# A change to a kernel

A Trainium2 kernel in raw Bass. Each change is traced through the code before it is run; then its result is given, and at the end why.

## The inputs

From the reference program:

~~~python
D_MODEL = 1024
BATCH = 1
SEQ = 256
DEPTH = 4
N_MIXERS = 3
N_A = (DEPTH + 2) // 3
N_B = (DEPTH + 1) // 3
N_C = DEPTH // 3
EPS = 1e-6
GM_CHUNK = 128
GM_GROUPS = 8
GM_INNER = 2 * D_MODEL
GM_GROUP_DIM = GM_INNER // GM_GROUPS
MLA_HEADS = 8
MLA_Q_RANK = D_MODEL // 4
MLA_KV_RANK = D_MODEL // 8
MLA_NOPE = 128
MLA_ROPE = 64
MLA_V = 128
ROPE_THETA = 10000.0
ATTN_BLOCK = 128
HG_HEADS = 8
HG_DK = 128
HG_DV = D_MODEL // HG_HEADS
HG_CHUNK = 64
FF_DIM = 2816
CONV_W = 3
DEPTH_2 = 2
D_MIX = D_MODEL
GROUP_DIM = 64
W_A = D_MIX // 4
W_SSD = D_MIX // 2
W_CONF = D_MIX - W_A - W_SSD
A_CONV = 3
SSD_HEAD_DIM = 64
SSD_HEADS = W_SSD // SSD_HEAD_DIM
SSD_GROUPS = 2
SSD_STATE = 128
SSD_CONV = 4
SSD_CHUNK = 128
SSD_XBC = W_SSD + 2 * SSD_GROUPS * SSD_STATE
CONF_KERNEL = 31
IN_COLS = 3 * W_A + W_SSD + SSD_XBC + SSD_HEADS + 2 * W_CONF
D_FF = ((8 * D_MODEL // 3 + 127) // 128) * 128
N_EXPERTS = 8
TOP_K = 2
D_FF_EXPERT = 7 * D_MODEL // 2
MOE_BLOCK = 128
EPS_2 = 1e-5
def setup_inputs(seed=0):
    out = dict(first_inputs(seed))
    for name, value in second_inputs(seed + 1).items():
        if name != "x":
            out[name + "_2"] = value
    return out
def setup_inputs(seed=0):
    import zlib
    import numpy as np
    out = dict(_drawn_inputs(seed))
    spreads = {}
    factors = {'conf_ln_g_2': 3.507,
     'conf_ln_b_2': 4.223,
     'norm_final_2': 8.125,
     'mla_q_norm_g': 3.006,
     'ssd_norm_w_2': 3.172,
     'norm_ffn_2': 2.934}
    for name, (base, spread) in spreads.items():
        noise = np.random.default_rng([zlib.crc32(name.encode()), seed]).standard_normal(out[name].shape)
        drawn = base * np.exp(spread * noise) if base else spread * noise
        out[name] = __import__('jax').numpy.asarray(drawn.astype(out[name].dtype))
    for name, factor in factors.items():
        out[name] = (out[name] * factor).astype(out[name].dtype)
    return out
~~~

## The kernel

This version passes the check below. Parts that the changes do not touch are left out, as marked.

~~~python
from contextlib import ExitStack
import concourse.bass as bass
from concourse import mybir
import numpy as np
F32 = mybir.dt.float32
I32 = mybir.dt.int32
ALU = mybir.AluOpType
ACT = mybir.ActivationFunctionType
AX_X = mybir.AxisListType.X
P = 128
TOK = 256
D = 1024
KD = D // P
# ... lines 14 to 32 left out
GROUPS = [(0, 1), (3, 2, 4), (5, 6)]
BATCHES = [(1,), (0, 3), (2,), (5,), (4, 6)]
# ... lines 35 to 39 left out
UP_CHUNKS = [(4, 512), (4, 512), (4, 512), (2, 256)]
# ... lines 41 to 53 left out
LAST_BATCH = len(BATCHES) - 1
LEVELS = [128, 64, 32, 16, 8, 4, 2, 1]
NEG = -1e30
RING = 4
SLAB_TILES = 16
ADA_TILES = 6 * D // P
ADA_FIRST = 16
ADA_RING = 4
ADA_DEEP = 8
ADA_MIXER = ADA_TILES // 2
FIRST_PARTS = [(0, 2), (2, 4), (4, 6), (6, 7), (7, 8)]
SLABS = {
    "gm_in": (2 * GM_INNER // 256, 16), "gm_out": (8, 16),
    "mla_a": (2, 16), "mla_qb": (2, 12), "mla_kvb": (1, 16), "mla_o": (4, 16),
    "hg_in": (16, 16), "hg_o": (4, 16), "ff_up": (KF, 16), "ff_down": (9, 16), "ff_last": (4, KF // 2),
    "hy_in": (11, 16), "hy_out": (4, 16), "sw_up": (KF, 16), "sw_down": (9, 16), "sw_last": (4, KF // 2),
}
def expert_order():
    yield 0, 0
    yield 0, 1
    for group in GROUPS:
        for c in range(len(UP_CHUNKS)):
            for r in group:
                if r:
# ... lines 78 to 84 stand in the diff
class ExpertCounts:
    def __init__(self):
        self.slot, self.made, self.parts, self.bank_made, self.needs, self.number = {}, {}, {}, {}, {}, {}
        slot = made = parts = 0
        bank, held, n = {}, {}, 0
        for step in [None] + list(expert_order()) + ["end"]:
            if step not in (None, "end"):
                r, c = step
                self.slot[step] = slot
                slot += DOWN_SLOTS if c == "down" else UP_CHUNKS[c][0]
                if c != "down":
                    self.made[step], self.parts[step] = made, parts
                    self.bank_made[step] = [bank.get(u, 0) for u in range(units_of(r))]
                    for u in range(units_of(r)):
                        made += 1
                        bank[u] = made
                    parts += units_of(r) - 1
            jobs = {None: [("gather", 0)], "end": [("scatter", LAST_BATCH)]}.get(step) or SIDE.get(step, [])
            for kind, which in jobs:
                banks = {"gather": [6, 7][:(units_of(which) + 1) // 2], "flip": [6], "scatter": [7, 6, 7, 6]}[kind]
                for part, b in enumerate(banks):
                    self.number[kind, which, part] = n
                    self.needs[kind, which, part] = held.get(b, 0)
# ... lines 108 to 112 left out
    for kind, i in stages:
# ... lines 114 to 128 left out
STAGES = [("ada", 0), ("gmlp", 0), ("ffn", 0), ("mla", 1), ("ffn", 1), ("hgrn", 2), ("ffn", 2),
          ("gmlp", 3), ("ffn", 3), ("final_1", 0),
          ("hybrid", 0), ("swiglu", 0), ("hybrid", 1), ("moe", 1), ("final_2", 0)]
def column_layout():
    at, n = {}, 0
    for name, cols in [
# ... lines 135 to 139 left out
        ("norm_ffn_2", 2 * KD), ("norm_final_2", KD), ("inv_freq", 1), ("rope_sign", 1),
# ... lines 141 to 191 left out
class Count:
    def __init__(self, sem):
        self.sem = sem
# ... lines 195 to 201 left out
    def wait(self, eng, n=1):
        self.seen[eng] = self.seen.get(eng, 0) + n
        eng.wait_ge(self.sem, self.seen[eng])
    def now(self, eng):
        return self.seen.get(eng, 0)
    def skip(self, eng, n):
        self.seen[eng] = self.seen.get(eng, 0) + n
def build(nc, ins, out, stages=STAGES):
# ... lines 210 to 214 left out
    with ExitStack() as ctx:
        def sb(name, shape, dt=F32):
            return ctx.enter_context(nc.sbuf_tensor(name, shape, dt))
        def sem(name):
            return ctx.enter_context(nc.semaphore(name))
        ring = sb("ring", [P, RING, SLAB_TILES * P])
        X = sb("X", [P, KD, TOK])
        HT = sb("HT", [P, 2 * KD, TOK])
        H, T = HT[:, 0:KD, :], HT[:, KD:2 * KD, :]
        C = sb("C", [P, 4, 2, TOK])
# ... lines 225 to 227 left out
        S = sb("S", [P, 2, TOK])
# ... lines 229 to 255 left out
        def V(name, i=0, n=1):
            return vec[:, COL[name] + i:COL[name] + i + n]
# ... lines 258 to 322 left out
        pair_added = [sem(f"pair_added{b}") for b in range(RING)]
        values_summed = Count(sem("values_summed"))
        put_together = Count(sem("put_together"))
        taps_made = Count(sem("taps_made"))
        part_done = Count(sem("part_done"))
        part_copied = Count(sem("part_copied"))
        conv_step = sem("conv_step")
        plan_ready = sem("plan_ready")
        u_turned = sem("u_turned")
        moe_ready = [sem(f"moe_ready{b}") for b in range(BUFFERS)]
        guest_ready = sem("guest_ready")
        early_ready = sem("early_ready")
        moe_used = sem("moe_used")
        up_done = sem("up_done")
        gate_done = sem("gate_done")
        h_made = sem("h_made")
        h_turned = sem("h_turned")
        side_done = sem("side_done")
        side_taken = sem("side_taken")
        gates_put = sem("gates_put")
        put_done = sem("put_done")
        y_done = sem("y_done")
        y_second = sem("y_second")
# ... lines 346 to 351 stand in the diff
        hg_squared = Count(sem("hg_squared"))
        hg_gated = Count(sem("hg_gated"))
        y_made = Count(sem("y_made"))
        CREDIT = 4
        freed = {"act": CREDIT, "dve": CREDIT}
        def norm_of(kind, i):
            fresh = kind == "final_2" or (kind, i) == ("gmlp", 0)
            if kind == "final_2":
                return fresh, None, COL["norm_final_2"], None, None
            if kind in ("hybrid", "swiglu", "moe"):
                return fresh, None, COL["norm_mix_2" if kind == "hybrid" else "norm_ffn_2"] + i * KD, None, None
            m = i * 48 + (24 if kind == "ffn" else 0)
            return fresh, m, COL["ffn_g" if kind == "ffn" else "mix_g"] + i * KD, m + KD, m + 2 * KD
        def early(kind, i):
            return kind in ("gmlp", "ffn", "mla", "hgrn", "hybrid", "swiglu") and (kind, i) != ("gmlp", 0)
        def run(do):
            for kind, i in stages:
                if kind == "final_1":
                    do["two_norms"]()
                elif kind != "ada" and (kind, i) != ("hybrid", 0):
                    do["norm"](kind, i)
                if not kind.startswith("final"):
                    do[kind](i)
# ... lines 375 to 378 left out
        for tile in range(ADA_FIRST, DEPTH * ADA_TILES):
# ... lines 380 to 388 left out
            ada_loads[ready] = ada_loads.get(ready, 0) + 1
            ada_places[tile] = buf, ready, 16 * ada_loads[ready], ada_users.get(b)
# ... lines 391 to 423 left out
        ring_order = sorted(range(2), key=lambda q: pair_free[q])
        slot_of = [first_slot[:, :], flat_a[:, KE * P:KE * P + SLOT], HT[:, :, :].rearrange("p a t -> p (a t)"),
                   B[:, 48:64, :].rearrange("p a t -> p (a t)"), B[:, 32:48, :].rearrange("p a t -> p (a t)"),
                   ring_flat[:, ring_order[0] * SLOT:(ring_order[0] + 1) * SLOT],
                   ring_flat[:, ring_order[1] * SLOT:(ring_order[1] + 1) * SLOT], UW[:, 0:SLOT]]
        squared = [B[:, 4 + 2 * m:6 + 2 * m, :] if m < 2 else B[:, 24 + 2 * m:26 + 2 * m, :] for m in range(4)]
        gate_buf = [flat_c[:, u * TOK:(u + 1) * TOK] for u in range(4)]
        hidden = [flat_c[:, 4 * TOK + u * TOK:4 * TOK + (u + 1) * TOK] for u in range(4)]
        seven_t = B[:, 32:54, :].rearrange("p a t -> p (a t)").rearrange("p (n k c) -> p n k c", n=4, c=P)
        seven_s, up_s, (up_t,) = [[b.rearrange("p (n k c) -> p n k c", n=4, c=P) for b in bs] for bs in (
            (B[:, 54:62, :].rearrange("p a t -> p (a t)"), flat_c),
            (UW[:, 0:SLAB_TILES * P], UW[:, KD * (TOK + 4):KD * (TOK + 4) + SLAB_TILES * P]),
            (A[:, 22:30, :].rearrange("p a t -> p (a t)"),))]
        up_out = [b.rearrange("p a t -> p (a t)") for b in (B[:, 62:64, :], A[:, 30:32, :])]
        folded = [T[:, 2 * n:2 * n + 2, :].rearrange("p a t -> p (a t)") for n in range(2)]
        gm_t = [B[:, lo:lo + 8, :].rearrange("p a t -> p (a t)").rearrange("p (n k c) -> p n k c", n=4, c=P)
                for lo in (16, 24)]
        gm_s = [b.rearrange("p (n k c) -> p n k c", n=4, c=P) for b in (B[:, 48:56, :].rearrange("p a t -> p (a t)"), flat_c)]
        H4 = H.rearrange("p (k j) (t c) -> p k j t c", j=2, t=2)
        A4 = A[:, 0:KF, :].rearrange("p (k j) (t c) -> p k j t c", j=2, t=2)
        conv = vec[:, COL["ff_conv"]:COL["ff_conv"] + DEPTH * KF * 8]
        conv = conv.rearrange("p (l m h c) -> p l m h c", l=DEPTH, m=KF, h=2, c=4)
        def seven_w(g):
            return ring[:, g % RING, :].rearrange("p (n k c) -> p n k c", n=4, c=P)
        counts = ExpertCounts()
# ... lines 449 to 456 stand in the diff
        spots_of = [base_spots[0:2], base_spots[2:4] + spare[0:1], base_spots, spare[0:2], spare[2:4], base_spots[0:3],
                    [base_spots[3], spare[0]]]
        batch_of = {r: b for b, rounds in enumerate(BATCHES) for r in rounds}
        flip_of = [0, 1, 0, 1, 0]
        def batch_at(r):
            return sum(RANK_UNITS[q] for q in BATCHES[batch_of[r]] if q < r)
        def made_before(r, c):
            if isinstance(r, int):
                return counts.made[r, c]
            return r * (4 * LOOP_UNITS) + (counts.units - RANKS * 4 * LOOP_UNITS + c * LOOP_UNITS)
        def parts_before(r, c):
            if isinstance(r, int):
                return counts.parts[r, c]
            return r * (4 * (LOOP_UNITS - 1)) + (counts.part_count - RANKS * 4 * (LOOP_UNITS - 1) + c * (LOOP_UNITS - 1))
        def slots_before(r, c):
            if isinstance(r, int):
                return counts.slot[r, c]
            return r * SLOTS + (UP_SLOTS if c == "down" else sum(n for n, _ in UP_CHUNKS[:c]))
        guest_parts = {GUESTS[0]: [(0, SLOT // 2, B[:, 24:32, :].rearrange("p a t -> p (a t)")),
                                   (SLOT // 2, 3 * SLOT // 4, B[:, 4:8, :].rearrange("p a t -> p (a t)")),
                                   (3 * SLOT // 4, SLOT, cact[:, :])],
                       GUESTS[1]: [(SLOT // 2, SLOT - 512, flat_a[:, 7 * TOK:13 * TOK])]}
        early_guest = [(0, SLOT // 4, con[:, CONST["mask"]:CONST["mask"] + 8 * P]),
# ... lines 480 to 504 left out
        squares_c = C[:, :, :, :].rearrange("p a b t -> p (a b) t")
        h_total = KD * sum(kind not in ("ada", "final_1", "moe") for kind, _ in stages)
        block = ctx.enter_context(nc.Block())
        def bank_uses(name):
            n = SLABS[name][0]
            who = {"gm_in": "act", "mla_a": "act", "mla_qb": "act", "mla_kvb": "act", "hg_in": "act"}.get(name, "dve")
            banks = {"gm_out": 4, "ff_down": 3, "ff_last": 1, "sw_down": 3, "sw_last": 1, "mla_qb": 6}.get(name, n)
            return banks, who
        before, total = {}, dict(freed)
# ... lines 514 to 528 left out
        def _(sp):
            sp.dma_start(cact[:, :], ins["c_rows"]).then_inc(c_ready, 16)
            sp.dma_start(X[:, :, :], ins["x"]).then_inc(in_ready, 16)
# ... lines 532 to 633 left out
            for r, c in expert_order():
                if r not in chosen:
                    sp.wait_ge(plan_ready, 1)
                    for q in next(group for group in GROUPS if r in group):
# ... lines 638 to 652 left out
        def _(pool):
# ... lines 654 to 659 left out
            for n in range(ADA_FIRST, DEPTH * ADA_TILES):
# ... lines 661 to 670 left out
                elif user is not None:
# ... lines 672 to 678 left out
        def _(pe):
# ... lines 680 to 801 left out
            def gemm_up_folded(i):
                sec = ("ff_up", i)
                g0, frees = first_slab[sec], fold_frees(i)
                for t in range(1, KF):
                    g, bank = g0 + t, ps[fold_banks(t)[0]]
                    slab_wait(g)
                    if t > 3:
                        pe.wait_ge(free_dve, before[sec]["dve"] + max(frees[m] for m in {4: (0,), 5: (1, 2)}.get(t, (t - 3,))))
# ... lines 810 to 850 left out
            def gemm_out(sec, src, tile_wait=None):
                g0 = first_slab[sec]
                for m in range(4):
                    slab_wait(g0 + m)
                    if tile_wait is None and m == 0:
                        banks_back(sec)
                    elif tile_wait is not None:
                        pe.wait_ge(free_act, before[sec]["act"] - 3 + m)
                    for j in range(2):
                        bank = ps[7][:, 0:TOK] if m == 3 and j else ps[m][:, j * TOK:(j + 1) * TOK]
                        for k in range(KD):
                            if tile_wait is not None and m == 0 and j == 0:
# ... lines 863 to 882 left out
            def last_sums(m):
                for k in (2 * m, 2 * m + 1):
                    for t in range(2):
                        last = mm(ps[3][:, t:t + 1], squared[m][:, k % 2, t * P:(t + 1) * P], mean[:, 0:1],
                                  start=k + t == 0, stop=k == KD - 1 and t == 1)
                return last
# ... lines 889 to 895 left out
            def norm(kind, i):
# ... lines 897 to 899 left out
                if early(kind, i):
                    first_product(first_section(kind, i), shift is not None, summed)
# ... lines 902 to 907 left out
                elif kind == "final_2":
# ... lines 909 to 1166 left out
            def hybrid(i):
# ... lines 1168 to 1253 left out
                for n in range(2, 22):
                    half(n // 2, n % 2)
                    for part in behind.get(n, []):
# ... lines 1257 to 1276 left out
            def moe(_):
# ... lines 1278 to 1316 left out
                def gather(r, loop=False):
                    nu = LOOP_UNITS if loop else units_of(r)
                    pe.wait_ge(put_done, r + 1)
                    for half in range((nu + 1) // 2):
                        if loop:
                            pe.wait_ge(side_taken, side_before(r - 1))
                        else:
                            bank_back("gather", r, half)
                        for u in range(2 * half, min(2 * half + 2, nu)):
                            for t in range(2):
                                for g in range(4):
                                    last = mm(ps[6 + half][g * UNIT:(g + 1) * UNIT, (u % 2) * TOK:(u % 2 + 1) * TOK],
                                              place[:, t, u * UNIT:(u + 1) * UNIT], h_tok[:, t, g * TOK:(g + 1) * TOK],
                                              start=(t == 0 and u % 2 == 0),
                                              stop=(t == 1 and (u % 2 == 1 or u == nu - 1)))
                        last.then_inc(side_done, 1)
                def flip(b, r=None):
                    if r is None:
                        pe.wait_ge(gates_put, b + 1)
                        bank_back("flip", b, 0)
                    else:
                        pe.wait_ge(gates_put, r + (len(BATCHES) - RANKS + 1))
                        pe.wait_ge(side_taken, side_before(r) + 1)
                    for t in range(2):
# ... lines 1341 to 1347 stand in the diff
                        pe.wait_ge(side_taken, side_before(r) + 2)
                    for m in range(4):
                        pe.wait_ge(y_done, last_round * 4 + (m + 1))
                        if r is not None:
                            pe.wait_ge(y_second, r * 4 + (m + 1))
                        if r is None:
                            bank_back("scatter", b, m)
                        elif m >= 2:
                            pe.wait_ge(side_taken, side_before(r) + (m + 1))
                        for j in range(2):
                            o = (2 * m + j) * P
# ... lines 1359 to 1370 stand in the diff
                def up(r, c):
                    nu, loop = units_of(r), not isinstance(r, int)
                    hg = gathered[1] if loop else gathered[tokens_of[r]]
                    slots, width = UP_CHUNKS[c]
                    per = KD // slots
                    n = sum(k for k, _ in UP_CHUNKS[:c]) if loop else counts.slot[r, c]
                    for j in range(slots):
                        slot_ready(r, n)
                        slot = slot_of[loop_buffer(n) if loop else turn_of(n) % BUFFERS]
                        for u in range(nu):
                            if not loop and c == 0 and j == 0 and u % 2 == 0:
                                pe.wait_ge(side_taken, counts.number["gather", r, u // 2] + 1)
                            if not loop and (r, c, j, u) == (2, 0, 0, 3):
                                pe.wait_ge(y_done, 4)
                            if j == 0 and loop and c == 0 and u == 0:
                                pe.wait_ge(h_made, made_before(r, 0))
                            elif j == 0 and loop and c:
                                pe.wait_ge(h_made, made_before(r, c - 1) + (u + 1))
                            elif j == 0 and not loop and counts.bank_made[r, c][u]:
                                pe.wait_ge(h_made, counts.bank_made[r, c][u])
                            for i in range(per):
                                k = j * per + i
                                for g in range(4):
                                    o = (4 * i + g) * width
                                    weights = guest(n, o, o + width) if not loop and n in GUESTS else slot[:, o:o + width]
                                    last = mm(ps[u][g * UNIT:(g + 1) * UNIT, 0:width],
                                              hg[:, u * TOK + k * UNIT:u * TOK + (k + 1) * UNIT], weights,
                                              start=(k == 0), stop=(k == KD - 1))
                            if u == nu - 1:
                                last.then_inc(moe_used, 1)
                            elif j == slots - 1:
                                last.then_inc(up_done, 1)
                        n += 1
                        if not loop and j == 1:
                            side((r, c))
                def down(r):
                    nu, loop = units_of(r), not isinstance(r, int)
                    n = UP_SLOTS if loop else counts.slot[r, "down"]
                    bank0 = 4 if loop else y_bank[r]
                    if loop:
                        pe.wait_ge(y_done, r * 4)
                        pe.wait_ge(y_second, r * 4)
                    elif y_bank_free[r]:
                        pe.wait_ge(y_done, 4 * y_bank_free[r])
                    for q in range(DOWN_SLOTS):
                        halves = loop and q == DOWN_SLOTS - 1
                        if not halves:
                            slot_ready(r, n)
                        slot = slot_of[loop_buffer(n) if loop else turn_of(n) % BUFFERS]
                        if q % 2 == 0:
                            pe.wait_ge(h_turned, made_before(r, q // 2) + nu)
                        for i in range(4):
                            if halves and i == 0:
                                pe.wait_ge(half_ready, r * 16 + (16 - 16 * RANKS))
                            elif halves and i == 2:
                                slot_ready(r, n)
                            f = 4 * q + i
                            for pair in range(nu // 2):
                                for g in (0, 2, 1, 3):
                                    last = mm(ps[bank0 + pair][g * UNIT:(g + 1) * UNIT, :], hidden_t(r, f, 2 * pair + g // 2),
                                              slot[:, i * D + g % 2 * 512:i * D + (g % 2 + 1) * 512],
                                              start=(f == 0), stop=(f == KE - 1))
                            for g in range(4 if nu % 2 else 0):
                                last = mm(ps[bank0 + nu // 2][g * UNIT:(g + 1) * UNIT, 0:TOK], hidden_t(r, f, nu - 1),
                                          slot[:, i * D + g * TOK:i * D + (g + 1) * TOK],
                                          start=(f == 0), stop=(f == KE - 1))
                        last.then_inc(moe_used, 1)
                        n += 1
                        if not loop and q == 1:
                            side((r, "down"))
                        if loop and q == 1:
# ... lines 1442 to 1463 left out
        def _(act):
# ... lines 1465 to 1477 left out
                    af(dst(t), ps[t][:, :], func).then_inc(free_act, 1)
                g0 += 4
                rounds = count // 4 - 1
                s = 4
                if rounds > 1:
                    with act.Fori(0, rounds) as i:
                        for b in range(4):
                            act.wait_ge(slab_done, i * 4 + (g0 + b + 1))
                            af(dst(i * 4 + (b + 4)), ps[b][:, :], func).then_inc(free_act, 1)
                    s += rounds * 4
                g0 -= 4
                for t in range(s, count):
                    act.wait_ge(slab_done, g0 + t + 1)
                    af(dst(t), ps[t % 4][:, :], func).then_inc(free_act, 1)
            def root(dst, src, n, e=0):
                return af(dst, src, ACT.Sqrt, bias=eps[:, e:e + 1], scale=1.0 / n)
            def tiles(buf, m0=0):
                return lambda m: buf[:, bass.ds(m * 2 + m0, 2), :].rearrange("p a t -> p (a t)")
            def norm(kind, i):
                _, shift, _, _, _ = norm_of(kind, i)
                if kind == "final_2":
                    act.wait_ge(last_summed, ends[0])
                else:
# ... lines 1501 to 1506 stand in the diff
                        act.wait_ge(ada_used, 2 * k + 2)
                        af(mod[:, k:k + 1], mod[:, k:k + 1], ACT.Identity, bias=V("ada_b", k))
                        step(af(acol[:, k:k + 1], mod[:, KD + k:KD + k + 1], ACT.Identity, bias=gcol[:, k:k + 1],
                                scale=V("mix_g", k)))
                        dve_act.wait(act)
                        af(H[:, k, :], T[:, k, :], ACT.Identity, bias=mod[:, k:k + 1], scale=acol[:, k:k + 1])\
                            .then_inc(h_ready.sem, 1)
                elif shift is not None:
                    for k in range(KD):
                        dve_act.wait(act)
                        af(H[:, k, :], T[:, k, :], ACT.Identity, bias=mod[:, shift + k:shift + k + 1])\
                            .then_inc(h_ready.sem, 1)
            def two_norms():
                stat_done.skip(act, 1)
                dve_act.wait(act)
                af(small[:, 24:26], small[:, 24:26], ACT.Sqrt)
                af(small[:, 28:30], small[:, 26:28], ACT.Sqrt, bias=eps[:, 1:2]).then_inc(root_done.tick(), 1)
            def ada(_):
                act.wait_ge(c_ready, 16)
                af(cact[:, :], cact[:, :], ACT.Silu).then_inc(act_done.tick(), 1)
                act.wait_ge(in_ready, 16)
                af(T[:, 4:8, :], X[:, 4:8, :], ACT.Square).then_inc(act_done.tick(), 1)
                af(small[:, 47:48], eps[:, 0:1], ACT.Sqrt)
                act.wait_ge(vec_ready, 16)
            def gmlp(i):
# ... lines 1532 to 1559 left out
                for c in range(2):
                    ins = af(ws_tok[:, c, :], wsbs[:, 0:GM_GROUPS * P], ACT.Identity, scale=small[:, 22 + c:23 + c])
# ... lines 1562 to 1565 left out
            def ffn(i):
# ... lines 1567 to 1580 left out
                def centre(m):
# ... lines 1582 to 1594 left out
                    for half in range(2):
                        c = COL["ff_conv"] + i * KF * 8 + m * 8 + half * 4
                        ins = af(C[:, m % 4, half, :], src[:, half * TOK:(half + 1) * TOK], ACT.Identity,
                                 bias=vec[:, c + 3:c + 4], scale=vec[:, c + 2:c + 3])
# ... lines 1599 to 1628 left out
            def mla(_):
# ... lines 1630 to 1636 left out
                for t in range(2):
                    ins = af(A[:, t, :], S[:, t, :], ACT.Identity, scale=V("q_norm", t))
# ... lines 1639 to 1641 left out
                af(A[:, 2, :], ps[1][:, 0:TOK], ACT.Identity, scale=V("kv_norm"))
# ... lines 1643 to 1645 left out
                for m in range(6):
# ... lines 1647 to 1656 left out
                    if m == 2:
                        latent_summed.wait(act)
                        af(small[:, 24:26], ps[6][:, 0:2], ACT.Sqrt, bias=eps[:, 0:1], scale=D / Q_RANK)
                        af(small[:, 26:28], ps[6][:, 2:4], ACT.Sqrt, bias=eps[:, 0:1], scale=D / KV_RANK)\
# ... lines 1661 to 1663 left out
                for b in range(4):
# ... lines 1665 to 1668 left out
                    af(B[:, 32 + 2 * b:34 + 2 * b, :].rearrange("p a t -> p (a t)"), [ps[4], ps[5], ps[7], ps[6]][b][:, :],
                       ACT.Identity, scale=small[:, 26 + b // 2:27 + b // 2]).then_inc(free_act, 1)
                def exps(h):
                    top_ready.wait(act)
                    s, o = soft[h % 3], 8 * (h % 3)
                    af(s[:, 0:P], s[:, 0:P], ACT.Exp, bias=small[:, o:o + 1], scale=-1.0, accum_out=small[:, o + 4:o + 5])
                    af(s[:, P:384], s[:, P:384], ACT.Exp, bias=small[:, o + 1:o + 2], scale=-1.0,
# ... lines 1676 to 1689 left out
            def hgrn(_):
# ... lines 1691 to 1761 left out
                for b in range(4):
                    pe_done.wait(act)
                    ins = af(B[:, 16 + 2 * b:18 + 2 * b, :].rearrange("p a t -> p (a t)"), ps[4 + b][:, :], ACT.Ln,
                             bias=eps[:, 0:1], scale=1.0 / P)
                step(ins)
                for b in range(4):
                    af(B[:, 16 + 2 * b:18 + 2 * b, :], B[:, 16 + 2 * b:18 + 2 * b, :], ACT.Exp, scale=-0.5)\
                        .then_inc(act_done.tick(), 1)
                pair_out(15, ACT.Silu, B[:, 30:32, :].rearrange("p a t -> p (a t)"))
            def hybrid(i):
                sec, g0 = ("hy_in", i), first_slab[("hy_in", i)]
                d0 = before[sec]["dve"]
                def last_taps(t, k0):
                    act.wait_ge(slab_done, g0 + t + 1)
                    for j in range(2):
                        w = COL["conv_ssd"] + (i * 8 + k0 + j) * 5
                        ins = af(B[:, 4 + k0 + j, :], ps[t % 4][:, j * TOK:(j + 1) * TOK], ACT.Identity,
                                 bias=vec[:, w + 4:w + 5], scale=vec[:, w + 3:w + 4])
                    ins.then_inc(tap_ready.tick(), 1)
                def distances(q):
                    act.wait_ge(decays_spread, 16 * (i + 1))
                    for h in (2 * q, 2 * q + 1):
                        row = hy_rows[:, h, :]
                        af(hy_l[:, h, 0:TOK], row, ACT.Relu, bias=hy_cols[:, 2, h:h + 1], scale=-1.0)
                        ins = af(hy_l[:, h, TOK:384], row[:, P:TOK], ACT.Relu, bias=hy_cols[:, 3, h:h + 1], scale=-1.0)
                    ins.then_inc(diff_made.tick(), 1)
                def decays(q, n):
                    diff_made.own(act)
                    for r in range(q, q + n):
                        af(hy_l[:, 2 * r:2 * r + 2, :], hy_l[:, 2 * r:2 * r + 2, :], ACT.Exp, scale=-1.0)\
# ... lines 1792 to 1798 left out
                af(small[:, 0:1], V("a_log", i), ACT.Exp)
# ... lines 1800 to 1823 left out
                af(small[:, 24:28], ps[4][:, 0:4], ACT.Sqrt, bias=eps[:, 1:2], scale=D / 256)\
# ... lines 1825 to 1828 left out
                af(small[:, 28:30], ps[7][:, 0:2], ACT.Sqrt, bias=eps[:, 1:2], scale=D / W_CONF)\
                    .then_inc(act_done.tick(), 1)
                dve_act.wait(act)
                for k in range(2):
                    ins = af(B[:, 30 + k, :], A[:, 2 + k, :], ACT.Silu, bias=V("conf_ln_b", i * 2 + k),
                             scale=V("conf_ln_g", i * 2 + k))
                ins.then_inc(act_pe.tick(), 1)
            def moe(_):
                dve_act.wait(act)
                for t in range(2):
                    act.wait_ge(u_turned, t + 1)
                    for n in (2 * t, 2 * t + 1):
                        ins = af(B[:, 8 + 2 * n:10 + 2 * n, :].rearrange("p a t -> p (a t)"), ps[n][:, :], ACT.Identity,
                                 scale=small[:, 24 + t:25 + t])
# ... lines 1843 to 1853 left out
                def rows(r):
                    nu, loop = units_of(r), not isinstance(r, int)
                    bank0, at = (4, 0) if loop else (y_bank[r], batch_at(r))
                    dst = y_slot[0 if loop else flip_of[batch_of[r]]]
                    if loop:
                        af(small[:, 47:48], eps[:, 0:1], ACT.Sqrt)
                    act.wait_ge(moe_used, slots_before(r, "down") + DOWN_SLOTS)
                    if loop:
# ... lines 1862 to 1868 left out
                            rows_at = slice((at + u) * UNIT, (at + u + 1) * UNIT)
                            if u == nu - 1 and nu % 2:
                                for g in (2 * half, 2 * half + 1):
                                    ins = af(dst[rows_at, g * TOK:(g + 1) * TOK],
                                             ps[bank0 + u // 2][g * UNIT:(g + 1) * UNIT, 0:TOK], ACT.Copy)
                            else:
                                g = 2 * (u % 2) + half
                                ins = af(dst[rows_at, half * 512:(half + 1) * 512],
                                         ps[bank0 + u // 2][g * UNIT:(g + 1) * UNIT, :], ACT.Copy)
                        ins.then_inc(y_done, 2)
                act.wait_ge(plan_ready, 2)
                for r, c in expert_order():
                    if c == "down":
                        rows(r)
                    else:
                        gates(r, c)
                end = act.value_load(plan_i[0:1, ENTRIES:ENTRIES + 1], min_val=EXPERTS, max_val=ENTRIES)
                ends.append(end)
                with act.Fori(RANKS, end) as r:
                    for c in range(len(UP_CHUNKS)):
                        gates(r, c)
                    rows(r)
# ... lines 1891 to 1897 stand in the diff
                 "hybrid": hybrid, "swiglu": swiglu, "moe": moe})
        @block.vector
        def _(dve):
            tt, ts, stt = nc.vector.tensor_tensor, nc.vector.tensor_scalar, nc.vector.scalar_tensor_tensor
            mixer_tiles = [0] * DEPTH
            def step(ins):
                ins.then_inc(dve_step.tick(), 1)
                dve_step.own(dve)
            def wide(ap, n):
                return ap.rearrange("p (o t) -> p o t", o=1).to_broadcast([P, n, TOK])
            def diagonals(dst, n, cols):
                each = cols.rearrange("p (n o) -> p n o", o=1).to_broadcast([P, n, P])
                return tt(dst, ident.rearrange("p (o c) -> p o c", o=1).to_broadcast([P, n, P]), each, ALU.mult)
            def square(k, n=2, to=T):
                xs = X[:, k:k + n, :]
                return tt(to[:, k:k + n, :], xs, xs, ALU.mult)
            def gather_squares(k, n, half=0, to=T):
                for t in range(k, k + n):
                    if t == 0:
                        continue
                    first = to[:, 0, :] if t == 1 else S[:, half, :]
                    ins = tt(S[:, half, :], first, to[:, t, :], ALU.add)
# ... lines 1920 to 1922 left out
            def times_gain(k, n, gain):
                for t in range(k, k + n):
                    ins = ts(X[:, t, :], X[:, t, :], vec[:, gain + t:gain + t + 1], None, ALU.mult)
                return ins
            def u_tiles(nxt, k, n):
                for t in range(k, k + n):
                    if nxt[0] == "final_1":
                        col = V("norm_mix_2", t)
                    else:
                        _, shift, gain, _, _ = norm_of(*nxt)
                        col = acol[:, t:t + 1] if shift is not None else vec[:, gain + t:gain + t + 1]
                    ins = ts(U[:, t, 0:TOK], X[:, t, :], col, None, ALU.mult)
                ins.then_inc(u_ready.tick(), 1)
            def next_columns(nxt):
                _, shift, gain, scale, _ = norm_of(*nxt)
                if shift is not None:
                    nc.vector.tensor_copy(U[:, :, TOK:TOK + 1], mod[:, shift:shift + KD].rearrange("p (k o) -> p k o", o=1))
                    step(stt(out=acol[:, :], in0=mod[:, scale:scale + KD], scalar=1.0, in1=vec[:, gain:gain + KD],
# ... lines 1941 to 2025 left out
            def residual(sec, per_bank, gated, nxt, between=lambda m: None, gain=None, seven=None, pairs=UP_PAIRS):
# ... lines 2027 to 2034 left out
                def add(m, k, n, bank):
                    if gated:
                        for j in range(n):
                            ins = stt(out=X[:, k + j, :], in0=bank[:, j * TOK:(j + 1) * TOK],
                                      scalar=gcol[:, k + j:k + j + 1], in1=X[:, k + j, :], op0=ALU.mult, op1=ALU.add)
                    else:
                        xs = X[:, k:k + n, :].rearrange("p a t -> p (a t)")
                        ins = tt(xs, xs, bank[:, 0:n * TOK], ALU.add)
                    return ins
                to = squares_c if nxt[0] == "moe" else T
                ahead = nxt[0] in ("final_1", "moe") or early(*nxt)
                for m in range(3):
# ... lines 2047 to 2053 left out
                    if gain is not None:
# ... lines 2055 to 2069 left out
                if gain is not None:
# ... lines 2071 to 2082 left out
                if gain is not None:
                    step(times_gain(7, 1, gain))
                    step(tt(T[:, 6, :], X[:, 7, :], X[:, 7, :], ALU.mult))
# ... lines 2086 to 2093 left out
                if shifted:
                    step(ins)
                    for j in range(2):
                        ins = ts(S[:, j, :], S[:, j, :], ps[5 * j][:, TOK:TOK + 1], None, ALU.add)
                ins.then_inc(y0_made.tick(), 1)
                y0_made.own(dve)
            def gate_columns(gate):
                step(ts(gcol[:, :], mod[:, gate:gate + KD], 1.0, None, ALU.add))
            def norm(kind, i):
                fresh, shift, gain, scale, gate = norm_of(kind, i)
                if kind == "moe" or (kind, i) == ("gmlp", 0):
                    return
                if shift is not None:
                    if not early(kind, i):
                        stt(out=acol[:, :], in0=mod[:, scale:scale + KD], scalar=1.0, in1=vec[:, gain:gain + KD],
                            op0=ALU.add, op1=ALU.mult)
                    if gate < ADA_FIRST or gate >= ADA_TILES // 2:
                        gate_columns(gate)
                stat_done.skip(dve, 1)
                root_done.wait(dve)
                step(nc.vector.reciprocal(small[:, 24:26], small[:, 24:26]))
                diagonals(dg[:, :, :], 2, small[:, 24:26]).then_inc(diag_made.tick(), 1)
                spread_done.wait(dve)
# ... lines 2117 to 2122 stand in the diff
                    to = T if shift is not None else H
                    if early(kind, i):
                        ins = tt(to[:, k, :], U[:, k, 0:TOK], ps[6][:, TOK:512], ALU.mult)
                    else:
                        col = acol[:, k:k + 1] if shift is not None else vec[:, gain + k:gain + k + 1]
                        ins = stt(out=to[:, k, :], in0=X[:, k, :], scalar=col, in1=ps[6][:, TOK:512],
                                  op0=ALU.mult, op1=ALU.mult)
                    if shift is not None:
                        ins.then_inc(dve_act.tick(), 1)
                    else:
                        ins.then_inc(h_ready.sem, 1)
                if early(kind, i):
                    first_values(first_section(kind, i), shift is not None)
            def two_norms():
                stat_done.wait(dve)
                a, t, r = small[:, 24:26], small[:, 26:28], small[:, 28:30]
                step(ts(a, ps[6][:, 0:2], EPS, None, ALU.add))
                step(nc.vector.reciprocal(t, a))
                tt(t, t, ps[6][:, 2:4], ALU.mult).then_inc(dve_act.tick(), 1)
                root_done.wait(dve)
                nc.vector.reciprocal(a, a)
                step(nc.vector.reciprocal(r, r))
                step(tt(r, r, a, ALU.mult))
# ... lines 2146 to 2164 left out
            def ada_bias(lo, hi):
                dve.wait_ge(ada_used, hi)
                step(tt(mod[:, lo:hi], mod[:, lo:hi], V("ada_b", lo, hi - lo), ALU.add))
            def ada(_):
# ... lines 2169 to 2174 left out
                stt(out=gcol[:, :], in0=V("ada_b", KD, KD), scalar=1.0, in1=V("mix_g", 0, KD), op0=ALU.add, op1=ALU.mult)\
                    .then_inc(dve_act.tick(), 1)
                for k in range(KD):
# ... lines 2178 to 2189 left out
                    tt(T[:, k, :], X[:, k, :], ps[6][:, TOK:512], ALU.mult).then_inc(dve_act.tick(), 1)
# ... lines 2191 to 2206 left out
            def gmlp(i):
# ... lines 2208 to 2245 left out
                for g in range(GM_GROUPS):
                    for d in range(2):
                        ins = stt(out=sv_row[:, 2 * g + d, :], in0=ps[4 + g // 4][:, (g % 4) * P:(g % 4 + 1) * P],
                                  scalar=V("gm_ln_b", j * KG + 2 * g + d),
# ... lines 2250 to 2258 left out
                for q in range(4):
                    if i and q < 2:
                        ada_mixer_tiles(i, 2 + q)
                    for g in range(2 * q, 2 * q + 2):
                        pe_done.wait(dve)
                        for d in range(2):
                            row = sv_row[:, 2 * g + d:2 * g + d + 1, :].to_broadcast([P, 2, P])
                            ins = stt(out=B[:, 16 + 2 * g + d, :].rearrange("p (c t) -> p c t", c=2),
                                      in0=ps[6 + g % 2][:, 2 * d * P:2 * (d + 1) * P].rearrange("p (c t) -> p c t", c=2),
                                      scalar=V("gm_ln_g", j * KG + 2 * g + d), in1=row, op0=ALU.mult, op1=ALU.add)
# ... lines 2269 to 2301 left out
            def rope_angles():
# ... lines 2303 to 2305 left out
                step(ts(ang, B[:, 59, :], V("inv_freq"), None, ALU.mult))
# ... lines 2307 to 2314 left out
                ts(s, ang, V("rope_sign"), None, ALU.mult).then_inc(dve_act.tick(), 1)
            def ffn(i):
# ... lines 2317 to 2346 left out
                for m in range(KF + 2):
# ... lines 2348 to 2357 left out
                    if i + 1 < DEPTH and m in UP_TILES:
                        ada_next(n + UP_TILES.index(m))
# ... lines 2360 to 2471 left out
            def hgrn(_):
# ... lines 2473 to 2574 left out
                def gate(b):
                    o = B[:, 2 * b:2 * b + 2, :]
                    stt(out=o, in0=o, scalar=V("hg_norm"), in1=B[:, 24 + 2 * b:26 + 2 * b, :], op0=ALU.mult, op1=ALU.mult)\
# ... lines 2578 to 2600 left out
            def hybrid(i):
# ... lines 2602 to 2635 left out
                if i == 0:
# ... lines 2637 to 2639 left out
                    step(tt(X[:, :, :], X[:, :, :], wide(ps[6][:, TOK:512], KD), ALU.mult))
# ... lines 2641 to 2644 left out
                step(ts(B[:, 22, :], ps[4][:, TOK:512], V("dt_bias", i), None, ALU.add))
# ... lines 2646 to 2683 left out
                for q in range(4):
                    b = ps[5 + 2 * (q // 2)]
                    ins = stt(out=B[:, 44 + q, :], in0=B[:, 12 + q, :], scalar=V("d_skip", i * 4 + q),
# ... lines 2687 to 2697 left out
                for q in range(4):
                    ins = stt(out=B[:, 26 + q, :], in0=B[:, 44 + q, :], scalar=V("ssd_norm", i * 4 + q),
# ... lines 2700 to 2734 left out
            def moe(_):
# ... lines 2736 to 2850 left out
                def put_gates(b):
                    dst, at = gplace[flip_of[b]], 0
                    for r in BATCHES[b]:
# ... lines 2854 to 2858 left out
                def mult(r, c):
                    nu, half, loop = units_of(r), UP_CHUNKS[c][1] // 2, not isinstance(r, int)
                    def turn(u):
                        dve.wait_ge(h_made, made_before(r, c) + (u + 1))
                        nc.vector.transpose(hidden_t(r, 8 * c, u, half // UNIT), hidden[u][:, 0:half]).then_inc(h_turned, 1)
                    for u in range(nu):
                        if loop:
                            dve.wait_ge(h_turned, made_before(r, c - 1) + (u + 1) if c else made_before(r, 0))
                        elif counts.bank_made[r, c][u]:
                            dve.wait_ge(h_turned, counts.bank_made[r, c][u])
                        dve.wait_ge(gate_done, made_before(r, c) + (u + 1))
                        tt(hidden[u][:, 0:half], gate_buf[u][:, 0:half], ps[u][:, half:2 * half], ALU.mult)\
                            .then_inc(h_made, 1)
# ... lines 2872 to 2883 left out
                def add(at):
                    dve.wait_ge(side_taken, at)
                    for m in range(4):
                        dve.wait_ge(side_done, at + (m + 1))
                        xs = X[:, 2 * m:2 * m + 2, :].rearrange("p a t -> p (a t)")
                        tt(xs, xs, ps[7 - m % 2][:, :], ALU.add).then_inc(side_taken, 1)
                after_flip = {0: 2, 1: 3, 2: 4}
                def side(step):
                    for kind, which in SIDE.get(step, []):
# ... lines 2893 to 2903 left out
                nc.vector.memset(small[:, 46:47], 0.0).then_inc(last_squared, 4 * RANKS)
                nc.vector.memset(small[:, 45:46], 0.0).then_inc(last_summed, RANKS)
# ... lines 2906 to 2967 left out
def lay_out(v):
# ... lines 2969 to 3022 left out
    def taps(w, b, tiles):
        rows = [w] if b is None else [w, b[None]]
# ... lines 3025 to 3032 left out
    vectors = {
# ... lines 3034 to 3046 left out
        "norm_ffn_2": columns(f["norm_ffn_2"]), "norm_final_2": columns(f["norm_final_2"]),
# ... lines 3048 to 3079 left out
    ins = {k: nc.dram_tensor(k, x.shape, _mybir.dt.from_np(x.dtype), kind="ExternalInput").ap()
           for k, x in arrays.items()}
# ... lines 3082 to 3086 left out
~~~

## The check

Each version is built for the chip and then run in the instruction-level simulator with its race detector on. The run must end, and the outputs must be finite and agree with the reference within bounds. A version can fail by a data race, a semaphore race, a deadlock, NaN or inf, wrong values, a read of memory that it has not written, or a refusal by the build. The simulator fills memory that was never written with NaN and refuses most reads of bytes that still belong to an earlier tile.

## Change 1, to the kernel above

~~~diff
--- before.py
+++ after.py
@@ -78,7 +78,7 @@
                     yield r, c
                 elif c + 2 < len(UP_CHUNKS):
                     yield r, c + 2
-        for r in sorted(group):
+        for r in group:
             yield r, "down"
 def units_of(r):
     return RANK_UNITS[r] if isinstance(r, int) and r < RANKS else LOOP_UNITS
@@ -346,6 +346,7 @@
         half_ready = sem("half_ready")
         last_squared = sem("last_squared")
         last_summed = sem("last_summed")
+        scaled = sem("scaled")
         eps_ready = sem("eps_ready")
         sv_free = Count(sem("sv_free"))
         att_free = sem("att_free")
@@ -449,8 +450,9 @@
         assert counts.slots == RANKS * SLOTS
         LOOP_SIDE = 6
         tokens_of = [2, 0, 1, 2, 0, 1, 2, 1]
-        y_bank = [3, 4, 4, 3, 4, 4, 3]
-        y_bank_free = [0, 0, 2, 1, 3, 5, 4]
+        y_bank = [3, 4, 4, 3, 3, 4, 3]
+        y_bank_free = [0, 0, 2, 1, 3, 4, 5]
+        downs = [r for group in GROUPS for r in group]
         spare = [B[:, 4:8, :].rearrange("p a c -> p (a c)"), B[:, 28:32, :].rearrange("p a c -> p (a c)"),
                  con[:, CONST["mask"]:CONST["mask"] + 8 * P], con[:, CONST["sel"]:CONST["sel"] + 8 * P]]
         base_spots = [flat_a[:, u * KE * UNIT:(u + 1) * KE * UNIT] for u in range(4)]
@@ -1341,7 +1343,7 @@
                         last = nc.tensor.transpose(ps[6][:, t * P:(t + 1) * P], gplace[flip_of[b]][:, t, :], ident)
                     last.then_inc(side_done, 1)
                 def scatter(b, r=None):
-                    last_round = max(BATCHES[b]) if r is None else r
+                    last_round = max(downs.index(q) for q in BATCHES[b]) if r is None else r
                     if r is None:
                         pe.wait_ge(side_taken, counts.number["flip", b, 0] + 1)
                     else:
@@ -1359,12 +1361,11 @@
                             last = mm(ps[7 - m % 2][:, j * TOK:(j + 1) * TOK], y_slot[flip_of[b]][:, o:o + P],
                                       gplace_t[flip_of[b]], start=True, stop=True)
                         last.then_inc(side_done, 1)
-                        if r is not None and m:
-                            pe.wait_ge(last_squared, r * 4 + m)
-                            last_sums(m - 1)
                     if r is not None:
-                        pe.wait_ge(last_squared, r * 4 + 4)
-                        last_sums(3).then_inc(last_summed, 1)
+                        for m in range(4):
+                            pe.wait_ge(last_squared, r * 4 + (m + 1))
+                            last = last_sums(m)
+                        last.then_inc(last_summed, 1)
                 def side(step):
                     for kind, which in SIDE.get(step, []):
                         {"gather": gather, "flip": flip, "scatter": scatter}[kind](which)
@@ -1501,6 +1502,11 @@
                     stat_done.wait(act)
                 af(small[:, 24:26], ps[{"moe": 5, "final_2": 3}.get(kind, 6)][:, 0:2], ACT.Sqrt, bias=eps[:, 0:1] if shift is not None else eps[:, 1:2])\
                     .then_inc(root_done.tick(), 1)
+                if kind == "final_2":
+                    for k in range(4, KD):
+                        ins = af(squares_c[:, k, :], X[:, k, :], ACT.Identity, scale=V("norm_final_2", k))
+                        if k % 2:
+                            ins.then_inc(scaled, 1)
                 if (kind, i) == ("gmlp", 0):
                     dve_act.wait(act)
                     for k in range(KD):
@@ -1891,7 +1897,7 @@
                     for m in range(4):
                         act.wait_ge(side_taken, side_before(r) + (m + 3))
                         af(squared[m], X[:, 2 * m:2 * m + 2, :], ACT.Square).then_inc(last_squared, 1)
-                        for k in (2 * m, 2 * m + 1):
+                        for k in {1: range(0, 2), 3: range(2, 4)}.get(m, ()):
                             af(squares_c[:, k, :], X[:, k, :], ACT.Identity, scale=V("norm_final_2", k))
             act.wait_ge(eps_ready, 2)
             run({"norm": norm, "two_norms": two_norms, "ada": ada, "gmlp": gmlp, "ffn": ffn, "mla": mla, "hgrn": hgrn,
@@ -2117,6 +2123,8 @@
                 if kind == "final_2":
                     row = ps[6][:, TOK:512].rearrange("p (o t) -> p o t", o=1).to_broadcast([P, 2, TOK])
                     for m in range(4):
+                        if m >= 2:
+                            dve.wait_ge(scaled, m - 1)
                         tt(H[:, 2 * m:2 * m + 2, :], squares_c[:, 2 * m:2 * m + 2, :], row, ALU.mult).then_inc(h_ready.sem, 2)
                     return
                 for k in range(KD):
~~~

### Trace

1. The diff, hunk by hunk.
- `expert_order`: the downs of a group run in `group` order instead of sorted order. Only (3, 2, 4) changes: 2, 3, 4 becomes 3, 2, 4.
- A new semaphore `scaled`.
- `y_bank` for round 4 goes from 4 to 3; `y_bank_free` is renumbered; a list `downs` is added.
- `scatter`: `last_round` becomes a position in `downs`; the `last_sums` products (`ps[3]`) move behind all four scatter parts.
- ACT `norm` for final_2: scales tiles 4..7 of X into `squares_c` and increments `scaled`.
- ACT loop tail: scales only tiles 0..3, at m = 1 and m = 3.
- DVE final_2: waits on `scaled` for m = 2 and 3.

2. Sizes. `spots_of` holds 2, 3, 4, 2, 2, 3, 2 spots for rounds 0..6, and the guard `(r, c, j, u) == (2, 0, 0, 3)` confirms four units for round 2. A down takes bank0 plus one bank per two units. The new banks are r0: 3; r1: 4, 5; r3: 3; r2: 4, 5; r4: 3; r5: 4, 5; r6: 3.

3. Are the `y_bank_free` counts right? ACT completes four `y_done` per round, in `expert_order`. After r0, r1, r3, r2, r4, r5, r6 the counts are 4, 8, 12, 16, 20, 24, 28.
- r3 waits for 4 (r0 left bank 3).
- r2 waits for 8 (r1 left 4, 5).
- r4 waits for 12 (r3 left 3).
- r5 waits for 16 (r2 left 4, 5).
- r6 waits for 20 (r4 left 3).

Every entry names the previous down in its bank, so down against down closes with `pe.wait_ge(y_done, 4 * y_bank_free[r])`.

4. Do other writers use those banks? `up` writes `ps[u]`, u up to nu - 1. Only round 2 reaches u = 3, so bank 3 is shared by up(2, c) and by the downs of r0, r3, r4 and r6. For r0 the direction down-then-up is guarded by `pe.wait_ge(y_done, 4)`. The opposite direction, up(2, 3) followed by down(3), needs its own order.

5. The order on PE in that group. The last chunks are up(3, 3), up(2, 3), up(4, 3), and then come the downs. up(2, 3) writes `ps[0]` to `ps[3]`. Its product in `ps[3]` is read by the gate on ACT (lines left out) and, in plain sight, by DVE: `tt(hidden[u][:, 0:half], gate_buf[u][:, 0:half], ps[u][:, half:2 * half], ALU.mult)` with u = 3, followed by an increment of `h_made`.

6. What did the earlier order supply? down(2) came first, into banks 4 and 5, and its q = 6 performed `pe.wait_ge(h_turned, made_before(r, q // 2) + nu)`, which is made_before(2, 3) + 4. That count follows the DVE multiplication of unit 3, so a later down(3) could not reach bank 3 before the reader ended.

7. What does the new order supply? up(4, 3) has two units. Its waits are `counts.bank_made[r, c][u]` for u = 0 and 1, namely round 2's last uses of `ps[0]` and `ps[1]`. Numbering the made units of round 2 chunk 3 from M + 1, these are M + 1 and M + 2, while the reader of `ps[3]` is M + 4. Neither wait covers it.

8. down(3) then begins.
- `y_done` ≥ 4 has long been met.
- q = 0 waits for `h_turned` ≥ made_before(3, 0) + 2, from the first chunk of round 3, nine chunk steps earlier than up(2, 3).
- `slot_ready` concerns the weight slot; its body is left out.

The first product, `ps[bank0 + pair]` with bank0 = 3, f = 0 and `start=True`, then goes into bank 3.

9. Do the later waits of down(3) come in time? At q = 6 it waits for made_before(3, 3) + 2, which precedes round 2 chunk 3 in the made order, so even the last wait of down(3) does not reach M + 4. The order appears only in down(2), which is now behind. PE keeps its matmuls in program order, but that does not wait for an ACT or DVE reader. The Trainium skill's PSUM page says two engines on one bank and quadrant collide whatever the addresses, and that the hardware does not arbitrate.

10. Could `side((4, 3))`, issued at j = 1 of up(4, 3), supply the order? `SIDE` is left out. A gather there waits for `put_done` and `side_taken`; whether DVE signals either behind its multiplication of round 2 unit 3 is not printed. An accidental order is possible but no printed line gives it.

11. `scatter`: positions are batch 0: 1; batch 1 (0, 3): 2; batch 2: 3; batch 3: 5; batch 4: 6. Waits such as 2 * 4 + 1 match the cumulative `y_done`, so those counts are right. A residual question is whether `SIDE` holds a scatter of batch 2 under (3, "down"), which would now wait for a down behind it on PE. The table is left out, so this remains only a possibility of a hang.

12. The loop tail. `last_sums(m)` still waits for `last_squared` ≥ r * 4 + m + 1 before reading `squared[m]`, and its four groups are issued in the same sequence; `last` is the final product and carries `last_summed`. This closes.

13. Final scaling. Tiles 0, 1 are scaled at m = 1 and tiles 2, 3 at m = 3, behind `act.wait_ge(side_taken, side_before(r) + (m + 3))`, so those X tiles are complete. Tiles 4..7 are scaled after `act.wait_ge(last_summed, ends[0])`. `scaled` reaches 1 after tile 5 and 2 after tile 7; DVE waits for 1 at m = 2 and 2 at m = 3. Tiles 0..3 precede `root_done` on ACT's FIFO queue. The operands are SBUF with a per-partition scale, which is legal for ACT.

14. Weighing. The bank renumbering, scatter positions and `scaled` handshake hold. The reordered downs remove the only printed order between the readers of round 2's fourth unit in `ps[3]` and down(3)'s first write there. That is an unordered overwrite and a possible bank conflict, which the race detector would be expected to report. A hang through the unseen `SIDE` table ranks second. The forecast is a data race on PSUM bank 3.

Verdict before the run: it fails with a data race (chance of passing: 14 in 100).

### Result

The version failed with a data race.

~~~text
PsumBankConflict: PSUM bank conflict (core 0): PE WRITE(ps3) and the earlier Activation READ(ps3) both use PSUM bank 3, partitions 0-31, and nothing orders them: the earlier instruction is Activation instruction #989 and engine PE is only synchronized with Activation instructions through #987.
Prior Instruction I-17096 : ACT Activation wait:S[moe_used]>=82 out=[dt.float32@C_set+768:[[2048, 128], [1, 128]]] in=[dt.float32@ps3_set:[[512, 128], [1, 128]], 0, 1, 0] func=ActivationFunctionType.Silu  update:S[gate_done]++1
Current Instruction I-13047 :  PE Matmult wait:S[h_turned]>=22 out=[dt.float32@ps3_set:[[512, 32], [1, 512]]] in=[dt.float32@HT_set:[[4096, 128], [1, 512]], dt.float32@B_set+1024:[[16384, 128], [1, 32]]] start_tensor_calc=True stop_tensor_calc=False tile_size=(128, 32) tile_position=(0, 0) 
~~~

## Trying a fix

Step 8 found this fault. PE's `h_turned` >= 22 is 20 + 2, the first slot of `down(3)`; Activation #989, waiting for `moe_used` >= 82, is the gate of `up(2, 3)` on unit 3. A wait for that unit's `h_made`, before the slots, must restore the order.

~~~diff
--- before.py
+++ after.py
@@ -1414,4 +1414,6 @@
                     elif y_bank_free[r]:
                         pe.wait_ge(y_done, 4 * y_bank_free[r])
+                    if not loop and r == 3:
+                        pe.wait_ge(h_made, made_before(2, 3) + 4)
                     for q in range(DOWN_SLOTS):
                         halves = loop and q == DOWN_SLOTS - 1
~~~

`made_before(2, 3)` is 46, so PE waits for `h_made` >= 50. DVE raises it after `gate_done` and its own read of `ps[3]`, which covers both readers. The products and side jobs this needs stand earlier on PE, so no cycle is visible. The later downs in bank 3 follow through `y_done`. A second fault may remain in left-out lines, chiefly a scatter placed by `SIDE` under the old down order. Chance of passing: 77 in 100.

The patched version passed the check.

The pass confirms that this wait is enough under the race detector; it shows no hang through `SIDE`, and the version was not run on a chip. It cures the fault and keeps the new down order, giving up only the overlap of `down(3)`'s first products with the ACT and DVE work on the results of `up(2, 3)`. A wait for `h_turned` >= 50 at the same place would also serve. The forecast's "side jobs" rested on left-out lines.

## Why change 1 failed

The deciding rule comes from the Trainium skill's PSUM page: two engines on one bank and quadrant need an order, whatever the addresses, and the hardware does not arbitrate. Before the change `down(2)` ran first, in banks 4 and 5, and its q = 6 wait on `h_turned` protected bank 3 for the downs behind it. A chip is exposed to a collision or an overwritten gate input (not run).

The trace in hindsight. The forecast was right, by the right cause. Steps 6 to 8 decided it.

Step 8 is false in "nine chunk steps earlier": from (3, 0) to (2, 3) is ten steps, with nine chunks between. Step 9 is false in "only in `down(2)`": the q = 6 wait of `down(4)`, for `h_turned` >= 52, covers the readers too, but it also stands behind `down(3)`.

Step 5 rested the ACT read on left-out lines; the message shows it, a Silu from `ps3`. Step 10 left open an accidental order through `SIDE`; the message shows none reached #989. Step 11's possible hang also rested on the unseen table; the patched version keeps that down order and ends, so that fault is absent there.

To carry over. When matmul groups that share a PSUM bank are reordered, check which wait orders the last ACT and DVE readers of every other product in that bank before the new first write. A wait inside a group that moves later no longer protects the one that now precedes it.
